# A change to a kernel

A Trainium2 kernel in raw Bass. Each change is traced through the code before it is run; then its result is given, and at the end why.

## The inputs

From the reference program:

~~~python
D_MODEL = 1024
BATCH = 1
SEQ = 256
DEPTH = 2
N_MEM = 256
EPS = 1e-6
ROPE_THETA = 10000.0
ATT_HEADS = 8
ATT_KV_HEADS = 2
ATT_HEAD_DIM = D_MODEL // ATT_HEADS
IDX_HEADS = 4
IDX_DIM = 64
TOPK_MAX = 256
Q_BLOCK = 128
GDN_HEADS = 8
GDN_DK = 128
GDN_DV = 128
CONV_K = 4
CHUNK = 64
XATT_HEADS = 4
XATT_HEAD_DIM = D_MODEL // XATT_HEADS
FF_DIM = -(-8 * D_MODEL // (3 * 256)) * 256
A_Q = ATT_HEADS * ATT_HEAD_DIM
A_KV = ATT_KV_HEADS * ATT_HEAD_DIM
I_Q = IDX_HEADS * IDX_DIM
I_K = IDX_DIM
I_W = IDX_HEADS
B_QK = GDN_HEADS * GDN_DK
B_V = GDN_HEADS * GDN_DV
B_QKV = 2 * B_QK + B_V
B_A = GDN_HEADS
B_B = GDN_HEADS
G_A = A_Q
G_B = B_V
IN_SPLITS = (A_Q, A_KV, A_KV, I_Q, I_K, I_W, B_QKV, B_A, B_B, G_A, G_B)
IN_COLS = A_Q + 2 * A_KV + I_Q + I_K + I_W + B_QKV + B_A + B_B + G_A + G_B
kernel_name = "hybrid_dsa_gdn_parallel_block"
_drawn_inputs = setup_inputs
def setup_inputs(seed: int = 0) -> dict:
    key = jax.random.key(seed)
    ks = jax.random.split(key, 24)
    f32 = jnp.float32
    def dense(k, shape, fan_in):
        return jax.random.normal(k, shape, f32) * (fan_in ** -0.5)
    def gain(k):
        return 1.0 + 0.02 * jax.random.normal(k, (DEPTH, D_MODEL), f32)
    x = jax.random.normal(ks[0], (BATCH, SEQ, D_MODEL), f32)
    mem = jax.random.normal(ks[1], (BATCH, N_MEM, D_MODEL), f32)
    offsets = jax.random.randint(ks[2], (BATCH, 1), 0, 1024, dtype=jnp.int32)
    positions = offsets + jnp.arange(SEQ, dtype=jnp.int32)[None, :]
    dt = jnp.exp(jax.random.uniform(ks[6], (DEPTH, GDN_HEADS), f32,
                                    jnp.log(0.001), jnp.log(0.1)))
    return {
        "x": x,
        "mem": mem,
        "positions": positions,
        "norm_mix_pre": gain(ks[3]),
        "w_in": dense(ks[4], (DEPTH, D_MODEL, IN_COLS), D_MODEL),
        "conv_w": 0.5 * jax.random.normal(ks[5], (DEPTH, CONV_K, B_QKV), f32),
        "a_log": jnp.log(jax.random.uniform(ks[7], (DEPTH, GDN_HEADS), f32, 1.0, 16.0)),
        "dt_bias": dt + jnp.log(-jnp.expm1(-dt)),
        "gdn_norm": 1.0 + 0.02 * jax.random.normal(ks[8], (DEPTH, GDN_DV), f32),
        "w_out": dense(ks[9], (DEPTH, A_Q, D_MODEL), A_Q),
        "norm_mix_post": gain(ks[10]),
        "norm_x_pre": gain(ks[11]),
        "norm_mem": gain(ks[12]),
        "w_xq": dense(ks[13], (DEPTH, D_MODEL, D_MODEL), D_MODEL),
        "w_xkv": dense(ks[14], (DEPTH, D_MODEL, 2 * D_MODEL), D_MODEL),
        "w_xo": dense(ks[15], (DEPTH, D_MODEL, D_MODEL), D_MODEL),
        "norm_x_post": gain(ks[16]),
        "norm_ffn_pre": gain(ks[17]),
        "w_gu": dense(ks[18], (DEPTH, D_MODEL, 2 * FF_DIM), D_MODEL),
        "w_down": dense(ks[19], (DEPTH, FF_DIM, D_MODEL), FF_DIM),
        "norm_ffn_post": gain(ks[20]),
    }
def setup_inputs(seed=0):
    import zlib
    import numpy as np
    out = dict(_drawn_inputs(seed))
    spreads = {}
    factors = {'norm_x_pre': 3.009, 'norm_x_post': 2.948, 'norm_ffn_post': 3.622}
    for name, (base, spread) in spreads.items():
        noise = np.random.default_rng([zlib.crc32(name.encode()), seed]).standard_normal(out[name].shape)
        drawn = base * np.exp(spread * noise) if base else spread * noise
        out[name] = __import__('jax').numpy.asarray(drawn.astype(out[name].dtype))
    for name, factor in factors.items():
        out[name] = (out[name] * factor).astype(out[name].dtype)
    return out
~~~

## The kernel

This version passes the check below. Parts that the changes do not touch are left out, as marked.

~~~python
from contextlib import ExitStack
import numpy as np
import concourse.bass as bass
from concourse import mybir
ALU = mybir.AluOpType
ACT = mybir.ActivationFunctionType
AX_X = mybir.AxisListType.X
F32 = mybir.dt.float32
F32R = mybir.dt.float32r
BF16 = mybir.dt.bfloat16
I32 = mybir.dt.int32
P = 128
D = 1024
KT = D // P
S = 256
TILES = S // P
# ... lines 17 to 20 left out
IDX_HEADS, IDX_DIM = 4, 64
TOPK = min(256, S // 4)
CONV_K = 4
G_HEADS = 8
# ... lines 25 to 35 left out
STREAM = (
    [("xk", i) for i in range(3)] + [("iq", 0), ("small", 0), ("k", 0), ("v", 0)]
    + [("q", i) for i in range(4)]
    + [("bk", i) for i in range(4)] + [("bq", i) for i in range(4)] + [("bv", i) for i in range(4)]
    + [("ga", i) for i in range(4)] + [("gb", i) for i in range(4)]
    + [("xk", 3), ("xv", 0)] + [("out", i) for i in range(4)] + [("xv", i) for i in range(1, 4)]
# ... lines 42 to 45 left out
HALVES = 2 * len(STREAM)
RAWS, HIGHS = 5, 4
# ... lines 48 to 58 left out
C_AFTER, C_UPTO, C_IDXBIAS, C_LEVEL = (N_FIRST + n * P for n in range(4))
N_CONST = C_LEVEL + 64 * len(LEVELS)
R_CONV, R_MEM, R_GDN, R_DT, R_ALOG = 0, 96, 104, 105, 113
N_PARAM = 121
# ... lines 63 to 72 left out
        self.marks, self.banks = {}, {}
        self.held = {}
        self.after = {}
        self.layer = 0
class Steps:
    def __init__(self, plan, sem, name):
        self.plan, self.sem, self.name, self.count = plan, sem, name, 0
    def mark(self, what):
        self.count += 1
        self.plan.marks[self.name, self.plan.layer, what] = self.count
        return 1
    def at(self, layer, what):
        return self.sem, self.plan.marks.get((self.name, layer, what), 1)
def program(nc, plan, x_in, mem_in, pos_in, weights, params, pre_gains, post_gains, consts, consts_b, m_dram, t_dram, out):
    with ExitStack() as ctx:
        top = [SBUF_START]
        def sb(name, cols, dt=F32, at=None, skip=0):
# ... lines 90 to 97 left out
        def steps(name):
            return Steps(plan, ctx.enter_context(nc.semaphore(name)), name)
        def sem(name):
            return ctx.enter_context(nc.semaphore(name))
# ... lines 102 to 111 left out
        param_t = sb("param", N_PARAM)
# ... lines 113 to 116 left out
        gates_t = sb("gates", 2 * D * TILES)
        conv_t = sb("conv", 3 * D * TILES)
        th_t = sb("th", 1024)
        sq_t = sb("sq", 1024)
# ... lines 121 to 133 left out
        gain_t = sb("post_gain", D, F32, rc_t)
# ... lines 135 to 137 left out
        psum = ctx.enter_context(nc.psum_tensor("psum", [P, 8, 512], F32))
# ... lines 139 to 144 left out
        y_parts = feat(y_high_t), feat(y_low_t)
# ... lines 146 to 148 left out
        rope = rope_t[:, :].rearrange("p (w t) -> p w t", w=4)
        ident = const_t[:, C_IDENT:C_IDENT + P]
        after = const_t[:, C_AFTER:C_AFTER + P]
        upto = const_t[:, C_UPTO:C_UPTO + P]
        idx_bias = const_t[:, C_IDXBIAS:C_IDXBIAS + P]
# ... lines 154 to 158 left out
        gates = gates_t[:, :].rearrange("p (k t) -> p k t", t=S)
        conv = conv_t[:, :].rearrange("p (k t) -> p k t", t=S)
        th = th_t[:, :].rearrange("p (b n) -> p b n", b=2)
        sq = sq_t[:, :].rearrange("p (b n) -> p b n", b=2)
        grp = lambda t: t[:, 0:2048].rearrange("p (g h n) -> p g h n", g=4, h=4)
        decay, attn, m_up = grp(decay_t), grp(attn_t), grp(m_t)
        xn = ra_t[:, :].rearrange("p (c d) -> p c d", c=TILES)
        idx_relu = ra_t[:, 0:1024].rearrange("p (h s) -> p h s", h=IDX_HEADS)
        idx_val = ra_t[:, 1024:1536].rearrange("p (c s) -> p c s", c=TILES)
        iq = rb_t[:, 0:512].rearrange("p (b t) -> p b t", b=2)
        ik = rb_t[:, 512:768]
# ... lines 170 to 178 left out
        g_after = vx_t[:, :].rearrange("p (c h n) -> p c h n", c=TILES, h=G_HEADS)
# ... lines 180 to 189 left out
        o_tok = grp(m_t)
# ... lines 191 to 201 left out
        ss, rs = tiny(2), tiny(2)
        ss2, rs2 = tiny(2), tiny(2)
# ... lines 204 to 210 stand in the diff
        ss_kq = tiny(32).rearrange("p (c b) -> p c b", c=TILES)
        rk, v_scale, d_k, m_scale, o_eps, k_scale0 = two(), two(), two(), two(), two(), tiny(8)
        half_gdn = tiny(1)
        spare = tiny(1)
        mx, nmx, psumr, pinv = (tiny(16).rearrange("p (c h) -> p c h", c=TILES) for _ in range(4))
# ... lines 216 to 226 left out
        slots = steps("slots")
        mem_high_ready, mem_low_ready = sem("mem_high_ready"), sem("mem_low_ready")
        dve_part, act_part = steps("dve_part"), steps("act_part")
# ... lines 230 to 232 left out
        pe_gdn = steps("pe_gdn")
# ... lines 234 to 236 left out
        act_copy = steps("act_copy")
        act_gate = steps("act_gate")
        act_conv = steps("act_conv")
        act_att = steps("act_att")
        act_gdn = steps("act_gdn")
        act_ff = steps("act_ff")
        dve_norm = steps("dve_norm")
        dve_rope = steps("dve_rope")
        dve_gate = steps("dve_gate")
        dve_idx = steps("dve_idx")
        dve_conv = steps("dve_conv")
        dve_att = steps("dve_att")
        dve_gdn = steps("dve_gdn")
        dve_ff = steps("dve_ff")
        pool_norm = steps("pool_norm")
# ... lines 252 to 258 stand in the diff
        def bank(what):
            return psum[:, plan.banks.get((plan.layer, what), 0), :]
# ... lines 261 to 266 left out
        def y_tile(c):
            return psum[:, 4 + 2 * c:6 + 2 * c, :].rearrange("p b n -> p (b n)")
        def cols(ap, n):
            m = ap.shape[-1]
            return ap.unsqueeze(2).broadcast_to([P, m, n])
        def heads(ap, m):
            return ap.unsqueeze(1).broadcast_to([P, m, ap.shape[-1]])
        def even(t, s):
            return t.rearrange("p h (b w c) -> p (h b) w c", w=2, c=s)[:, :, 0, :]
        def highs(act, done, upto):
            for n in range(done[0], min(upto, TOTAL)):
                act.wait_ge(raw_loaded[n % RAWS], 16 * (n // RAWS + 1))
                if n >= HIGHS:
                    act.wait_ge(slots.sem, n - HIGHS + 1)
                nc.scalar.activation(high[:, n % HIGHS, :], raw[:, n % RAWS, :], ACT.Copy).then_inc(high_ready, 1)
                done[0] = n + 1
        def lows(eng, done, upto, mine):
            for n in range(done[0], min(upto, TOTAL)):
                k = n % RAWS
                if mine(n):
                    eng.wait_ge(high_ready, n + 1)
# ... lines 288 to 304 stand in the diff
            sp.dma_start(mem_block(kx_t)[:, 0, :], mem_in[0:P]).then_inc(mem_loaded[0], 16)
            sp.dma_start(const_t[:, 0:N_FIRST], consts[:, 0:N_FIRST]).then_inc(consts_loaded, 16)
# ... lines 307 to 322 left out
        def _(pe):
            pe.wait_ge(consts_loaded, 16)
            for j in range(4):
                c, half = j // 2, j % 2
# ... lines 327 to 331 left out
            for layer in range(DEPTH):
# ... lines 333 to 336 left out
                def mark(done, what):
                    plan.after[layer, what] = used[0]
                    return done.mark(what)
                def claim(what, reader, banks=range(7)):
                    b = min(banks, key=lambda b: ((b - turn[0]) % 8))
                    turn[0] = (b + 1) % 8
                    if b in last:
                        pe.wait_ge(*last[b][0].at(layer, last[b][1]))
                    last[b] = reader
                    plan.banks[layer, what] = b
                    return psum[:, b, :]
# ... lines 348 to 380 left out
                def norm_transposes(which):
                    for c in range(TILES):
                        pe.wait_ge(*dve_norm.at(layer, ("xn", which, c)))
# ... lines 384 to 391 left out
                for i in range(2):
                    wide(("xk", i), mem_gain, (act_copy, ("xk", i)), range(4))
                norm_transposes("mix")
# ... lines 395 to 401 stand in the diff
                for c in range(TILES):
                    for k in range(KT):
                        mm = product(o[:, S + 20 * c:S + 20 * c + 20], pick(h, lambda t: t[:, k, c * P:(c + 1) * P]),
                                     pick(w, lambda t: t[:, k * P:k * P + 20]), k == 0, k == KT - 1)
                mm.then_inc(slots.sem, mark(slots, ("small", 0)))
# ... lines 407 to 417 left out
                wide(("q", 0), h, (dve_rope, ("q", 0)))
                pe.wait_ge(*dve_rope.at(layer, "iq"))
                pe.wait_ge(*dve_rope.at(layer, "ik"))
                for c in range(TILES):
# ... lines 422 to 428 stand in the diff
                                           ik[lo:lo + 64, 0:keys], start=True, stop=True)
                        mm.then_inc(pe_idx.sem, mark(pe_idx, what))
                for i in range(1, 4):
                    wide(("q", i), h, (dve_rope, ("q", i)))
                misc = psum[:, 7, :]
# ... lines 434 to 438 left out
                def gram(kind, g, other, banks):
# ... lines 440 to 442 left out
                    for i in range(4):
                        hd = 4 * hh + i
# ... lines 445 to 474 left out
                for c in range(TILES):
                    pe.wait_ge(*dve_idx.at(layer, ("bias", c)))
                    pe.wait_ge(*dve_rope.at(layer, ("q", 3)))
                    keys, n_h = (c + 1) * P, 4 // (c + 1)
                    for j in range(HEADS // n_h):
                        what = ("scores", c, j)
                        o = claim(what, (act_att, what))
                        for i in range(n_h):
                            hd = n_h * j + i
# ... lines 484 to 555 left out
                for s in LEVELS:
# ... lines 557 to 576 left out
                    for g in range(4):
# ... lines 578 to 582 left out
                        tr.then_inc(pe_gdn.sem, mark(pe_gdn, what))
                def solve(g):
                    what = ("solved", g)
                    o = claim(what, (dve_gdn, ("v_new", g)))
                    pe.wait_ge(*act_gdn.at(layer, ("t_up", LEVELS[-1], g)))
                    pe.wait_ge(*dve_gdn.at(layer, ("v_tok" if g < 2 else "rhs", g)))
                    for i in range(4):
                        mm = pe.matmul(o[:, i * P:(i + 1) * P], t_up[:, g, i, :], rhs[:, g, i, :], start=True, stop=True)
# ... lines 591 to 597 stand in the diff
                for g in range(2):
                    solve(g)
                for g in range(2):
# ... lines 601 to 606 left out
                    mm.then_inc(pe_gdn.sem, mark(pe_gdn, what))
                for g in range(2):
                    what = ("ks", g)
                    o = claim(what, (dve_gdn, what))
                    pe.wait_ge(*act_gdn.at(layer, ("state", g)))
                    for i in range(4):
                        hd = 4 * g + i
# ... lines 614 to 617 left out
                for g in range(2):
                    what = ("qs", g)
                    o = claim(what, (dve_gdn, what))
                    for i in range(4):
                        hd = 4 * g + i
                        mm = pe.matmul(o[:, i * P:(i + 1) * P], conv[:, 8 + hd, P:S], state[:, hd, :], start=True, stop=True)
                    mm.then_inc(pe_gdn.sem, mark(pe_gdn, what))
# ... lines 625 to 628 left out
                    read_out(g)
                pe.wait_ge(mem_high_ready, 4 * layer + 4)
# ... lines 631 to 637 stand in the diff
                    for i in range(2):
                        hd = 2 * j + i
                        for c in range(TILES):
                            tr = pe.transpose(o[:, i * S + c * P:i * S + (c + 1) * P], o_tok[:, 2 * c + hd // 4, hd % 4, :], ident)
                    tr.then_inc(pe_gdn.sem, mark(pe_gdn, what))
                def values(i):
                    if i % 2 == 0:
                        xv[i // 2] = [claim(("xv", c, i // 2), (act_copy, ("xv", c, i // 2)), (i + c,)) for c in range(TILES)]
# ... lines 646 to 659 stand in the diff
                norm_transposes("x")
                values(3)
                pe.wait_ge(*dve_part.at(layer, ("h_low", "x", 1, 1)))
                for i in range(4):
                    wide(("xq", i), h, (act_copy, ("xq", i)), range(4, 8))
                for c in range(TILES):
                    for j in range(2):
                        what = ("xs", c, j)
                        o = claim(what, (act_att, what), range(4))
                        pe.wait_ge(*act_copy.at(layer, ("xq", 2 * j + 1)))
                        for i in range(2):
                            hd = 2 * j + i
# ... lines 672 to 693 left out
                banks = y_banks("xo")
# ... lines 695 to 700 left out
                def down(i):
# ... lines 702 to 709 left out
                                mm.then_inc(pe_out.sem, mark(pe_out, "down"))
                        mm.then_inc(slots.sem, mark(slots, ("down", i) if k else (("down", i), "first")))
# ... lines 712 to 720 left out
        def _(act):
# ... lines 722 to 728 left out
            done = [0]
            highs(act, done, 1)
            for j in range(4):
                c, half = j // 2, j % 2
                act.wait_ge(mem_pe, j + 1)
                nc.scalar.activation(mem_feat[:, 4 * half:4 * half + 4, c * P:(c + 1) * P],
                                     psum[:, j, :].rearrange("p (k t) -> p k t", k=4), ACT.Copy).then_inc(mem_act, 1)
            def mem_highs(half):
                for k in range(4 * half, 4 * half + 4):
                    ins = nc.scalar.activation(mem_gain[0][:, k, :], mem_feat[:, k, :], ACT.Copy, scale=param_t[:, R_MEM + k:R_MEM + k + 1])
                ins.then_inc(mem_high_ready, 1)
# ... lines 740 to 743 left out
            highs(act, done, HIGHS)
            act.wait_ge(table, TABLE_STEPS)
            nc.scalar.activation(rope, angles, ACT.Sin).then_inc(tables_act, 1)
            act.wait_ge(mem_pool, 2 * TILES)
# ... lines 748 to 754 stand in the diff
                def load_pre_gain(row):
                    act.dma_start(pre_gain_t[:, :], pre_gains[layer * 3 + row:layer * 3 + row + 1, :].broadcast_to([P, D]))\
# ... lines 757 to 760 left out
                def h_highs(which):
                    for c in range(TILES):
                        for half in range(2):
# ... lines 764 to 766 left out
                            nc.scalar.activation(h[0][:, 4 * half:4 * half + 4, c * P:(c + 1) * P],
                                                 bank(what).rearrange("p (k t) -> p k t", k=4), ACT.Copy).then_inc(act_part.sem, act_part.mark(what))
# ... lines 769 to 805 left out
                def copy(out, src, producer, what, done, name, **kw):
                    high_parts(ahead(what, 3))
                    act.wait_ge(*producer.at(layer, what))
                    nc.scalar.activation(out, src, ACT.Copy, **kw).then_inc(done.sem, done.mark(name))
# ... lines 810 to 812 left out
                def keys_out(i):
                    copy(flat(kx[:, 2 * i:2 * i + 2, :]), bank(("xk", i)), slots, ("xk", i), act_copy, ("xk", i))
                keys_out(0)
                keys_out(1)
# ... lines 817 to 823 stand in the diff
                nc.scalar.activation(a_exp, param_t[:, R_ALOG:R_ALOG + 8], ACT.Exp).then_inc(act_gdn.sem, act_gdn.mark("a"))
                act.wait_ge(*dve_gate.at(layer, "abs"))
                nc.scalar.activation(ga_e, ga_abs, ACT.Exp, scale=-1.0).then_inc(act_gdn.sem, act_gdn.mark("e"))
                act.wait_ge(*dve_gate.at(layer, "w"))
                nc.scalar.activation(ga_ln, ga_w, ACT.Ln).then_inc(act_gdn.sem, act_gdn.mark("ln"))
                copy(flat(v_tok), bank(("v", 0)), slots, ("v", 0), act_copy, "v", scale=0.5)
                for c in range(TILES):
                    keys = (c + 1) * P
                    if c == 1:
                        act.wait_ge(*dve_idx.at(layer, ("score", 0)))
# ... lines 834 to 867 left out
                        .then_inc(act_conv.sem, act_conv.mark(("sq", j)))
# ... lines 869 to 877 left out
                for c in range(TILES):
                    keys, n_h = (c + 1) * P, 4 // (c + 1)
                    for j in range(HEADS // n_h):
                        high_parts(ahead(("scores", c, j), 3))
                        act.wait_ge(*dve_att.at(layer, ("max", c, j)))
                        for i in range(n_h):
                            hd = n_h * j + i
                            ins = nc.scalar.activation((p0, p1)[c][:, hd, :], bank(("scores", c, j))[:, i * keys:(i + 1) * keys], ACT.Exp,
# ... lines 886 to 903 left out
                def gate(part, i, block0):
# ... lines 905 to 924 left out
                for s in LEVELS:
                    for g in range(4):
                        copy(flat(t_up[:, g, :, :]), bank(("t_up", s, g)), pe_gdn, ("t_up", s, g), act_gdn, ("t_up", s, g))
                    if s in LEVELS:
                        mem_highs(s // 64)
                load_gain(0)
# ... lines 931 to 948 stand in the diff
                load_pre_gain(1)
# ... lines 950 to 953 left out
                for c in range(TILES):
                    for j in range(2):
                        high_parts(ahead(("xs", c, j), 3))
                        act.wait_ge(*dve_att.at(layer, ("xmax", c, j)))
                        for i in range(2):
                            hd = 2 * j + i
                            ins = nc.scalar.activation(px[:, c, hd, :], bank(("xs", c, j))[:, i * S:(i + 1) * S], ACT.Exp,
# ... lines 961 to 977 left out
                    nc.scalar.activation(th[:, i % 2, :], bank(("gate", i)), ACT.Tanh, scale=0.5).then_inc(act_ff.sem, act_ff.mark(("tanh", i)))
# ... lines 979 to 993 left out
        def _(pool):
            nc.gpsimd.memset(attn_t[:, :], 0.0).then_inc(zeros_ready, 1)
            pool.wait_ge(consts_loaded, 16)
            for c in range(TILES):
                pool.wait_ge(mem_act, c + 1)
                nc.gpsimd.tensor_tensor(rs[:, c:c + 1], ss[:, c:c + 1], eps_col, ALU.add).then_inc(mem_pool, 1)
# ... lines 1000 to 1007 stand in the diff
                    pool.wait_ge(*ready.at(layer, what))
                    nc.gpsimd.tensor_tensor(r, sums, more, ALU.add).then_inc(pool_norm.sem, pool_norm.mark(("mean", name)))
# ... lines 1010 to 1016 left out
                def postnorm(part, product):
# ... lines 1018 to 1022 left out
                                .then_inc(pool_norm.sem, pool_norm.mark(("half", part, c)))
                    for c in range(TILES):
                        low_parts(ahead(product, 2 if part == "mix" else 1))
                        if product != "down":
                            pool.wait_ge(*pool_norm.at(layer, ("half", part, c)))
# ... lines 1028 to 1034 left out
                for g in range(4):
                    c, hh = g // 2, g % 2
                    o = oscale[:, c, 4 * hh:4 * hh + 4]
# ... lines 1038 to 1055 stand in the diff
            dve.wait_ge(consts_loaded, 16)
            for c in range(TILES):
# ... lines 1058 to 1063 left out
            def then(ins):
                count[0] += 1
                ins.then_inc(table, 1)
# ... lines 1067 to 1076 left out
            def mem_lows(half, count):
                dve.wait_ge(mem_high_ready, count)
                for k in range(4 * half, 4 * half + 4):
                    ins = V.scalar_tensor_tensor(out=mem_gain[1][:, k, :], in0=mem_feat[:, k, :], scalar=param_t[:, R_MEM + k:R_MEM + k + 1],
                                                 in1=mem_gain[0][:, k, :].bitcast(F32), op0=ALU.mult, op1=ALU.subtract)
                ins.then_inc(mem_low_ready, 1)
            mem_lows(0, 1)
# ... lines 1084 to 1090 stand in the diff
            then(nc.vector.scalar_tensor_tensor(out=turns, in0=ang, scalar=-1.0, in1=ang, op0=ALU.mult, op1=ALU.max))
            then(nc.vector.tensor_scalar(angles[:, 0::2, :], turns.rearrange("p (n t) -> p n t", n=2), -1.0, PI / 2, ALU.mult, ALU.add))
# ... lines 1093 to 1098 left out
            for layer in range(DEPTH):
                plan.layer = layer
                def link(ins, done, name):
                    ins.then_inc(done.sem, done.mark(name))
                    dve.wait_ge(*done.at(layer, name))
                def prenorm(which, row):
                    dve.wait_ge(pre_loaded, 16 * (3 * layer + row + 1))
                    for c in range(TILES):
                        dve.wait_ge(*pool_norm.at(layer, ("pre", which, c)))
                        V.scalar_tensor_tensor(out=xn[:, c, :], in0=x[:, c, :], scalar=rs[:, c:c + 1], in1=pre_gain_t[:, :], op0=ALU.mult, op1=ALU.mult)\
                            .then_inc(dve_norm.sem, dve_norm.mark(("xn", which, c)))
                    for c in range(TILES):
                        for half in range(2):
                            what = ("h", which, c, half)
                            low_parts(ahead(what, 2))
                            dve.wait_ge(*act_part.at(layer, what))
                            to = slice(4 * half, 4 * half + 4), slice(c * P, (c + 1) * P)
                            V.tensor_tensor(h[1][:, to[0], to[1]], bank(what).rearrange("p (k t) -> p k t", k=4),
                                            h[0][:, to[0], to[1]].bitcast(F32), ALU.subtract).then_inc(dve_part.sem, dve_part.mark(("h_low", which, c, half)))
                def postnorm(part, product, row, final=False):
                    start = 0 if product == "down" else 512
                    if start:
                        low_parts(ahead((product, 1), 2))
# ... lines 1122 to 1139 stand in the diff
                        else:
                            ins.then_inc(dve_norm.sem, dve_norm.mark(("x", part, c)))
                            if part == "mix":
                                low_parts(ahead((product, LAST[product]), 3 + c))
                def rotate(what, key, out, blocks, cos, half, name, buf):
                    src = bank(key)[:, 0:blocks * S].rearrange("p (b t) -> p b t", b=blocks)
                    tmp = rope_tmp[:, buf, 0:blocks * S].rearrange("p (b t) -> p b t", b=blocks)
                    low_parts(ahead(key, 2))
                    dve.wait_ge(*slots.at(layer, key))
                    for lo in range(0, P, half):
                        o = lo ^ half
# ... lines 1151 to 1179 stand in the diff
                    rotate("q", ("q", i), q[:, 2 * i:2 * i + 2, :], 2, 0, 64, ("q", i), (i + 1) % 2)
                for c in range(TILES):
                    if c == 1:
                        low_parts(ahead(("logits", 0, 1), 5))
# ... lines 1184 to 1198 stand in the diff
                            rotate_q(2)
                            V.memset(spare, 0.0)
                        dve.drain()
                        V.max(top8, val)
# ... lines 1203 to 1242 left out
                for c in range(TILES):
                    keys, n_h = (c + 1) * P, 4 // (c + 1)
# ... lines 1245 to 1288 left out
                def eliminate(steps):
                    for k in steps:
# ... lines 1291 to 1295 left out
                        ins = V.tensor_tensor(rest, rest, tmp, ALU.subtract)
# ... lines 1297 to 1340 left out
                for g in range(2):
# ... lines 1342 to 1344 left out
                    V.tensor_tensor(rhs[:, 2 + g, :, :], rhs[:, 2 + g, :, :], pred, ALU.subtract).then_inc(dve_gdn.sem, dve_gdn.mark(("rhs", 2 + g)))
# ... lines 1346 to 1354 left out
                for g in range(4):
                    c, hh = g // 2, g % 2
                    s4 = slice(4 * hh, 4 * hh + 4)
# ... lines 1358 to 1365 stand in the diff
                    V.scalar_tensor_tensor(out=oscale[:, c, s4], in0=oss[:, c, s4], scalar=1.0 / DH, in1=o_eps[:, c, s4],
# ... lines 1367 to 1382 stand in the diff
                    low_parts(ahead(("xs", c, j), 2))
                    dve.wait_ge(*pe_x.at(layer, ("xs", c, j)))
                    row_max(bank(("xs", c, j)).rearrange("p (h s) -> p h s", h=2), c, 2 * j, 2, X_DH ** -0.5, ("xmax", c, j))
                def x_normalise(c, j):
                    dve.wait_ge(*act_att.at(layer, ("xs", c, j)))
# ... lines 1388 to 1391 left out
                for j in range(4):
                    low_parts(ahead(("ox", j), 2))
                    dve.wait_ge(*act_att.at(layer, ("ox", j)))
# ... lines 1395 to 1398 left out
                for i in range(FF_SLOTS):
                    low_parts(ahead(("gate", i), 2))
                    dve.wait_ge(*act_ff.at(layer, ("tanh", i)))
                    link(V.scalar_tensor_tensor(out=sq[:, i % 2, :], in0=th[:, i % 2, :], scalar=1.0, in1=bank(("gate", i)),
                                                op0=ALU.add, op1=ALU.mult), dve_ff, ("silu", i))
                    low_parts(ahead(("up", i), 2))
                    dve.wait_ge(*slots.at(layer, ("up", i)))
                    V.scalar_tensor_tensor(out=sq[:, i % 2, :], in0=sq[:, i % 2, :], scalar=0.5, in1=bank(("up", i)),
                                           op0=ALU.mult, op1=ALU.mult).then_inc(dve_ff.sem, dve_ff.mark(("ff", i)))
                    dve.wait_ge(*act_part.at(layer, ("ff", i)))
                    V.tensor_tensor(ff[1][:, i % 3, :, :].rearrange("p k t -> p (k t)"), sq[:, i % 2, :],
                                    ff[0][:, i % 3, :, :].rearrange("p k t -> p (k t)").bitcast(F32), ALU.subtract)\
                        .then_inc(dve_part.sem, dve_part.mark(("ff_low", i)))
# ... lines 1412 to 1418 stand in the diff
    return t[:, :].rearrange("p (c d) -> p c d", c=TILES)
def flat(ap):
    return ap.rearrange("p a b -> p (a b)")
# ... lines 1422 to 1442 left out
def lay_out(inputs):
    w = {k: np.asarray(v) for k, v in inputs.items()}
    stream = np.zeros((DEPTH, HALVES, P, HALF), np.float32)
    def blocks(m):
        return m.reshape(-1, P, m.shape[1]).transpose(1, 0, 2)
    for layer in range(DEPTH):
        w_in = w["w_in"][layer]
        part = lambda name: w_in[:, COL[name]:COL[name] + SIZES[name]]
# ... lines 1451 to 1472 left out
    for layer in range(DEPTH):
# ... lines 1474 to 1482 left out
    for layer in range(DEPTH):
# ... lines 1484 to 1495 left out
    plan = Plan()
    for _ in range(2):
# ... lines 1498 to 1505 left out
~~~

## The check

Each version is built for the chip and then run in the instruction-level simulator with its race detector on. The run must end, and the outputs must be finite and agree with the reference within bounds. A version can fail by a data race, a semaphore race, a deadlock, NaN or inf, wrong values, a read of memory that it has not written, or a refusal by the build. The simulator fills memory that was never written with NaN and refuses most reads of bytes that still belong to an earlier tile.

## Change 1, to the kernel above

~~~diff
--- before.py
+++ after.py
@@ -204,7 +204,9 @@
         ss2a, more = tiny(2), tiny(2)
         small = tiny(2 * 20).rearrange("p (c n) -> p c n", c=TILES)
         two = lambda: tiny(16).rearrange("p (c h) -> p c h", c=TILES)
-        ga_x, ga_abs, ga_e, ga_w, ga_ln, ga_t, ga_r, g_tok, beta = (two() for _ in range(9))
+        ga_abs, ga_w, ga_ln, ga_r, g_tok, beta = (two() for _ in range(6))
+        ga_x, ga_t, ga_e = (psum[:, 7, n:n + 16].rearrange("p (c h) -> p c h", c=TILES) for n in (64, 80, 96))
+        after_psum = psum[:, 7, P:2 * P]
         a_exp = tiny(8)
         top8 = tiny(8)
         e_last, e_cum = tiny(8), tiny(8)
@@ -252,7 +254,6 @@
         x_ready = sem("x_ready")
         table = sem("table")
         pool_gdn = steps("pool_gdn")
-        pool_part = steps("pool_part")
         pre_loaded = sem("pre_loaded")
         t_cleared, m_stored, m_gathered, t_scattered, t_loaded = (sem(n) for n in ("t_cleared", "m_stored", "m_gathered", "t_scattered", "t_loaded"))
         zeros_ready = sem("zeros_ready")
@@ -288,17 +289,20 @@
                     eng.tensor_tensor(low[:, k, :], raw[:, k, :], high[:, n % HIGHS, :].bitcast(F32), ALU.subtract).then_inc(low_ready[k], 1)
                 done[0] = n + 1
         def vector_low(n):
-            return n % 3 == 2
+            part, i = STREAM[n % HALVES // 2]
+            if n < 6:
+                return n % 3 == 2
+            if part in ("bk", "bq", "bv"):
+                return False
+            if part == "xk" and i < 3 or part == "xv" and i > 0 or (part, i) in (("xo", 3), ("gate", 0), ("up", 0)):
+                return True
+            return n % (2 if part in ("gate", "up", "down") else 4) == 1
         def pool_low(n):
             return not vector_low(n)
         def diagonal(dram, b):
             return bass.AP(dram.tensor, b * BLOCK * (MATS * P + 1), [[P, MATS], [MATS * P, BLOCK], [1, BLOCK]])
         def ahead(what, extra):
-            return plan.after.get((plan.layer, what), 0) + extra + HIGHS - 3
-        def y_low(eng, layer, done, j):
-            eng.wait_ge(*act_part.at(layer, ("y", j)))
-            eng.tensor_tensor(flat(y_parts[1][:, 2 * j:2 * j + 2, :]), flat(y[:, 2 * j:2 * j + 2, :]),
-                              flat(y_parts[0][:, 2 * j:2 * j + 2, :]).bitcast(F32), ALU.subtract).then_inc(done.sem, done.mark(("y_low", j)))
+            return plan.after.get((plan.layer, what), 0) + extra
         block = ctx.enter_context(nc.Block())
         @block.sync
         def _(sp):
@@ -395,7 +399,7 @@
                 wide(("xk", 2), mem_gain, (act_copy, ("xk", 2)), range(4))
                 pe.wait_ge(*dve_part.at(layer, ("h_low", "mix", 1, 1)))
                 wide(("iq", 0), h, (dve_rope, "iq"))
-                o = claim(("small", 0), (act_copy, "small"))
+                o = claim(("small", 0), (dve_gate, "x"))
                 n = HALF_AT["small", 0]
                 wide_half(o[:, 0:S], n, h).then_inc(slots.sem, mark(slots, "ik"))
                 w = weights_here(n + 1)
@@ -422,7 +426,7 @@
                     keys = (c + 1) * P
                     for odd in range(2):
                         what = ("logits", c, odd)
-                        o = claim(what, (act_att, what))
+                        o = claim(what, (dve_idx, ("score", c)) if odd else (act_att, what))
                         lo = 64 * odd
                         for b in range(2):
                             mm = pe.matmul(o[:, b * keys:(b + 1) * keys], iq[lo:lo + 64, b, c * P:(c + 1) * P],
@@ -591,7 +595,7 @@
                     mm.then_inc(pe_gdn.sem, mark(pe_gdn, what))
                 def read_out(g):
                     what = ("o", g)
-                    o = claim(what, (act_gdn, ("o", g)))
+                    o = claim(what, (dve_gdn if g >= 2 else act_gdn, ("o", g)))
                     for i in range(4):
                         mm = pe.matmul(o[:, i * P:(i + 1) * P], attn[:, g, i, :], v_new[:, g, i, :], start=True, stop=True)
                     mm.then_inc(pe_gdn.sem, mark(pe_gdn, what))
@@ -631,7 +635,7 @@
                 wide(("xk", 3), mem_gain, (act_copy, ("xk", 3)), range(4))
                 for j in range(G_HEADS // 2):
                     what = ("yb", j)
-                    o = claim(what, (dve_gdn, what), range(4, 8))
+                    o = claim(what, (dve_part, ("y_low", j)), ((4, 6, 5, 7)[j],))
                     if j % 2 == 0:
                         for g in (j // 2, 2 + j // 2):
                             pe.wait_ge(*dve_gdn.at(layer, ("o_norm", g)))
@@ -646,14 +650,14 @@
                     tall("xv", i, mem_gain, xv[i // 2])
                 xv = {}
                 values(0)
-                pe.wait_ge(*pool_part.at(layer, ("y_low", 1)))
-                y_banks = lambda part: [[claim((part, c, half), (dve_norm, ("x", part, c)), (4 + 2 * c + half,))
-                                         for c in range(TILES)] for half in range(2)]
-                banks = y_banks("out")
+                y_half = lambda part, half: [claim((part, c, half), (dve_norm, ("x", part, c)), (4 + 2 * c + half,)) for c in range(TILES)]
+                y_banks = lambda part: [y_half(part, half) for half in range(2)]
+                pe.wait_ge(*dve_part.at(layer, ("y_low", 1)))
+                banks = [y_half("out", 0)]
                 for i in range(4):
                     if i == 1:
-                        pe.wait_ge(*pool_part.at(layer, ("y_low", 2)))
                         pe.wait_ge(*dve_part.at(layer, ("y_low", 3)))
+                        banks.append(y_half("out", 1))
                     tall("out", i, y_parts, banks[i // 2])
                 values(1)
                 values(2)
@@ -748,7 +752,7 @@
             act.wait_ge(mem_act, TILES)
             for layer in range(DEPTH):
                 plan.layer = layer
-                high_parts = lambda upto: highs(act, done, upto)
+                high_parts = lambda upto: highs(act, done, upto + HIGHS - 3)
                 def square_x(which, c):
                     nc.scalar.activation(xn[:, c, :], x[:, c, :], ACT.Square, scale=D ** -0.5, accum_out=ss[:, c:c + 1])\
                         .then_inc(act_norm.sem, act_norm.mark(("ss", which, c)))
@@ -817,7 +821,7 @@
                 h_highs("mix")
                 keys_out(2)
                 high_parts(ahead(("small", 0), 3))
-                act.wait_ge(*dve_rope.at(layer, ("cos", "ik")))
+                act.wait_ge(*dve_rope.at(layer, "ik"))
                 copy(small, bank(("small", 0))[:, S:S + 40].rearrange("p (c n) -> p c n", c=TILES), slots, ("small", 0), act_copy, "small")
                 act.wait_ge(*act_copy.at(layer, "small"))
                 nc.scalar.activation(beta, small[:, :, 12:20], ACT.Tanh, scale=0.5).then_inc(act_gdn.sem, act_gdn.mark("beta"))
@@ -931,18 +935,19 @@
                 for g in range(2):
                     copy(flat(state[:, 4 * g:4 * g + 4, :]), bank(("state", g)), pe_gdn, ("state", g), act_gdn, ("state", g))
                 for g in range(4):
-                    copy(flat(o_tok[:, g, :, :]), bank(("o", g)), pe_gdn, ("o", g), act_gdn, ("o", g))
                     if g >= 2:
+                        high_parts(ahead(("o", g), 3))
                         act.wait_ge(*dve_gdn.at(layer, ("o", g)))
                         act.wait_ge(*dve_gdn.at(layer, ("oss", g - 2)))
                     else:
+                        copy(flat(o_tok[:, g, :, :]), bank(("o", g)), pe_gdn, ("o", g), act_gdn, ("o", g))
                         act.wait_ge(*act_gdn.at(layer, ("o", g)))
                         act.wait_ge(*dve_gdn.at(layer, ("rhs", 2 + g)))
                     nc.scalar.activation(th[:, g % 2, :], flat(o_tok[:, g, :, :]), ACT.Square).then_inc(act_gdn.sem, act_gdn.mark(("o_sq", g)))
                 keys_out(3)
                 for j in range(G_HEADS // 2):
                     act.wait_ge(*dve_gdn.at(layer, ("y", j)))
-                    nc.scalar.activation(flat(y_parts[0][:, 2 * j:2 * j + 2, :]), flat(y[:, 2 * j:2 * j + 2, :]), ACT.Copy)\
+                    nc.scalar.activation(flat(y_parts[0][:, 2 * j:2 * j + 2, :]), bank(("yb", j)), ACT.Copy)\
                         .then_inc(act_part.sem, act_part.mark(("y", j)))
                     if j == 1:
                         high_parts(ahead(("xk", 3), 4))
@@ -1000,8 +1005,8 @@
                 pool.wait_ge(mem_pool, 2 * c + 1)
                 nc.gpsimd.tensor_tensor(rs[:, c:c + 1], rs[:, c:c + 1], neghalf[:, 0:1], ALU.pow).then_inc(mem_pool, 1)
             done = [0]
-            low_parts = lambda upto: lows(nc.gpsimd, done, upto, pool_low)
-            low_parts(HIGHS)
+            low_parts = lambda upto: lows(nc.gpsimd, done, upto + HIGHS - 3, pool_low)
+            low_parts(3)
             for layer in range(DEPTH):
                 plan.layer = layer
                 def rsqrt(sums, r, ready, what, name, more=eps_col):
@@ -1038,18 +1043,14 @@
                     low_parts(ahead(("o", g), 2))
                     pool.wait_ge(*dve_gdn.at(layer, ("o_mean", g)))
                     nc.gpsimd.tensor_tensor(o, o, neghalf[:, 0:4], ALU.pow).then_inc(pool_gdn.sem, pool_gdn.mark(("o_scale", g)))
-                low_parts(ahead(("xk", 3), 3))
-                for j in range(3):
-                    y_low(pool, layer, pool_part, j)
-                    if j == 1:
-                        low_parts(ahead(("xk", 3), 4))
+                low_parts(ahead(("xk", 3), 4))
                 postnorm("mix", "out")
                 low_parts(ahead(("out", 3), 2))
                 prenorm("x", ("out", 3))
                 postnorm("x", "xo")
                 prenorm("ffn")
                 postnorm("ffn", "down")
-                low_parts((layer + 1) * HALVES + HIGHS)
+                low_parts((layer + 1) * HALVES + 3)
         @block.vector
         def _(dve):
             V = nc.vector
@@ -1084,7 +1085,7 @@
             mem_lows(1, 2)
             done = [0]
             low_parts = lambda upto: lows(V, done, upto, vector_low)
-            low_parts(HIGHS)
+            low_parts(3)
             then(nc.vector.tensor_scalar(ang, ang, PI_BELOW, -PI_BELOW, ALU.min, ALU.max))
             for n, sgn in enumerate((C_SGN_A, C_SGN_I)):
                 then(nc.vector.tensor_scalar(angles[:, 2 * n + 1, :], ang[:, n * S:(n + 1) * S], const_t[:, sgn:sgn + 1], None, ALU.mult))
@@ -1122,18 +1123,18 @@
                         dve.wait_ge(gain_loaded, 16 * (3 * layer + row + 1))
                         for c in range(TILES):
                             dve.wait_ge(*act_norm.at(layer, ("ss2a", part, c)))
-                            V.tensor_tensor(xn[:, c, 0:start], y_tile(c)[:, 0:start], gain_t[:, 0:start], ALU.mult)\
+                            V.tensor_tensor(y_tile(c)[:, 0:start], y_tile(c)[:, 0:start], gain_t[:, 0:start], ALU.mult)\
                                 .then_inc(dve_norm.sem, dve_norm.mark(("scaled_a", part, c)))
                     low_parts(ahead(product, 1))
                     if not start:
                         dve.wait_ge(gain_loaded, 16 * (3 * layer + row + 1))
                     for c in range(TILES):
                         dve.wait_ge(*act_norm.at(layer, ("ss2", part, c)))
-                        V.tensor_tensor(xn[:, c, start:D], y_tile(c)[:, start:D], gain_t[:, start:D], ALU.mult)\
+                        V.tensor_tensor(y_tile(c)[:, start:D], y_tile(c)[:, start:D], gain_t[:, start:D], ALU.mult)\
                             .then_inc(dve_norm.sem, dve_norm.mark(("scaled", part, c)))
                         dve.wait_ge(*dve_norm.at(layer, ("scaled", part, c)))
                         dve.wait_ge(*pool_norm.at(layer, ("post", part, c)))
-                        ins = V.scalar_tensor_tensor(out=x[:, c, :], in0=xn[:, c, :], scalar=rs2[:, c:c + 1], in1=x[:, c, :],
+                        ins = V.scalar_tensor_tensor(out=x[:, c, :], in0=y_tile(c), scalar=rs2[:, c:c + 1], in1=x[:, c, :],
                                                      op0=ALU.mult, op1=ALU.add)
                         if final:
                             ins.then_inc(x_ready, 1)
@@ -1151,29 +1152,31 @@
                         V.tensor_tensor(tmp[lo:lo + half], src[o:o + half],
                                         rope[o:o + half, cos + 1, :].unsqueeze(1).broadcast_to([half, blocks, S]), ALU.mult)\
                             .then_inc(dve_rope.sem, dve_rope.mark(("partner", name, lo)))
-                    link(V.tensor_tensor(out, src, heads(rope[:, cos, :], blocks), ALU.mult), dve_rope, ("cos", name))
-                    link(V.tensor_tensor(out, out, tmp, ALU.add), dve_rope, name)
+                    link(V.tensor_tensor(src, src, heads(rope[:, cos, :], blocks), ALU.mult), dve_rope, ("cos", name))
+                    link(V.tensor_tensor(out, src, tmp, ALU.add), dve_rope, name)
                 prenorm("mix", 0)
                 dve.wait_ge(tables_act, 1)
                 rotate("iq", ("iq", 0), iq, 2, 2, 32, "iq", 0)
                 rotate("ik", ("small", 0), ik.unsqueeze(1), 1, 2, 32, "ik", 1)
+                link(V.tensor_copy(after_psum, after), dve_gate, "after")
                 dve.wait_ge(*act_copy.at(layer, "small"))
-                link(V.tensor_tensor(ga_x, small[:, :, 4:12], heads(param_t[:, R_DT:R_DT + 8], TILES), ALU.add), dve_gate, "x")
-                link(V.scalar_tensor_tensor(out=ga_abs, in0=ga_x, scalar=-1.0, in1=ga_x, op0=ALU.mult, op1=ALU.max), dve_gate, "abs")
+                link(V.tensor_tensor(ga_x, bank(("small", 0))[:, S:S + 40].rearrange("p (c n) -> p c n", c=TILES)[:, :, 4:12], heads(param_t[:, R_DT:R_DT + 8], TILES), ALU.add), dve_gate, "x")
+                link(V.tensor_scalar(ga_abs, ga_x, -1.0, None, ALU.mult), dve_gate, "minus")
+                link(V.tensor_tensor(ga_abs, ga_x, ga_abs, ALU.max), dve_gate, "abs")
                 dve.wait_ge(*act_gdn.at(layer, "e"))
                 link(V.tensor_scalar(ga_w, ga_e, 1.0, None, ALU.add), dve_gate, "w")
                 link(V.scalar_tensor_tensor(out=ga_t, in0=ga_w, scalar=-1.0, in1=ga_e, op0=ALU.add, op1=ALU.subtract), dve_gate, "t")
                 link(V.reciprocal(ga_r, ga_w), dve_gate, "r")
                 link(V.tensor_tensor(ga_t, ga_t, ga_r, ALU.mult), dve_gate, "t2")
                 dve.wait_ge(*act_gdn.at(layer, "ln"))
-                link(V.tensor_tensor(ga_t, ga_ln, ga_t, ALU.subtract), dve_gate, "log1p")
-                link(V.scalar_tensor_tensor(out=ga_t, in0=ga_x, scalar=0.0, in1=ga_t, op0=ALU.max, op1=ALU.add), dve_gate, "softplus")
+                link(V.tensor_tensor(ga_ln, ga_ln, ga_t, ALU.subtract), dve_gate, "log1p")
+                link(V.scalar_tensor_tensor(out=ga_t, in0=ga_x, scalar=0.0, in1=ga_ln, op0=ALU.max, op1=ALU.add), dve_gate, "softplus")
                 link(V.scalar_tensor_tensor(out=g_tok, in0=ga_t, scalar=-1.0, in1=heads(a_exp, TILES), op0=ALU.mult, op1=ALU.mult), dve_gate, "g")
+                for c in range(TILES):
+                    V.tensor_tensor(g_after[:, c, :, :], heads(after_psum, G_HEADS), cols(g_tok[:, c, :], P), ALU.mult)\
+                        .then_inc(dve_gate.sem, dve_gate.mark(("g_after", c)))
                 link(V.tensor_scalar(beta, beta, 0.5, 0.5, ALU.mult, ALU.add), dve_gate, "beta")
                 V.tensor_scalar(half_gdn, param_t[:, R_GDN:R_GDN + 1], 0.5, None, ALU.mult).then_inc(dve_gate.sem, dve_gate.mark("half_gdn"))
-                for c in range(TILES):
-                    V.tensor_tensor(g_after[:, c, :, :], heads(after, G_HEADS), cols(g_tok[:, c, :], P), ALU.mult)\
-                        .then_inc(dve_gate.sem, dve_gate.mark(("g_after", c)))
                 rotate("k", ("k", 0), kT, 2, 0, 64, "k", 0)
                 rotate("q0", ("q", 0), q[:, 0:2, :], 2, 0, 64, ("q", 0), 1)
                 def rotate_q(i):
@@ -1184,15 +1187,16 @@
                         rotate_q(1)
                     keys = (c + 1) * P
                     val = idx_val[:, c, 0:keys]
-                    diag = idx_val[:, c, c * P:(c + 1) * P]
                     low_parts(ahead(("logits", c, 1), 2))
                     dve.wait_ge(*act_att.at(layer, ("logits", c, 0)))
                     dve.wait_ge(*act_att.at(layer, ("logits", c, 1)))
-                    link(V.tensor_scalar(val, idx_relu[:, 0, 0:keys], small[:, c, 0:1], None, ALU.mult), dve_idx, ("w0", c))
+                    acc = bank(("logits", c, 1))[:, 0:keys]
+                    acc_diag = acc[:, c * P:(c + 1) * P]
+                    link(V.tensor_scalar(acc, idx_relu[:, 0, 0:keys], small[:, c, 0:1], None, ALU.mult), dve_idx, ("w0", c))
+                    link(V.tensor_tensor(acc_diag, acc_diag, idx_bias, ALU.add), dve_idx, ("future", c))
                     for hd in range(1, IDX_HEADS):
-                        link(V.scalar_tensor_tensor(out=val, in0=idx_relu[:, hd, 0:keys], scalar=small[:, c, hd:hd + 1], in1=val,
+                        link(V.scalar_tensor_tensor(out=val if hd == 3 else acc, in0=idx_relu[:, hd, 0:keys], scalar=small[:, c, hd:hd + 1], in1=acc,
                                                     op0=ALU.mult, op1=ALU.add), dve_idx, ("score", c) if hd == 3 else ("w", c, hd))
-                    V.tensor_tensor(diag, diag, idx_bias, ALU.add)
                     for n in range(TOPK // 8):
                         low_parts(min(ahead(("logits", 0, 1), 2 + (14 * c + n) * 2 // 5), ahead(("bk", 1), 3)))
                         if c == 1 and n == 4:
@@ -1358,8 +1362,8 @@
                     if g == 3:
                         o_norm(0)
                     if g >= 2:
-                        dve.wait_ge(*act_gdn.at(layer, ("o", g)))
-                        V.tensor_tensor(flat(o_tok[:, g, :, :]), flat(o_tok[:, g, :, :]), sq[:, g % 2, :], ALU.add)\
+                        dve.wait_ge(*pe_gdn.at(layer, ("o", g)))
+                        V.tensor_tensor(flat(o_tok[:, g, :, :]), bank(("o", g)), sq[:, g % 2, :], ALU.add)\
                             .then_inc(dve_gdn.sem, dve_gdn.mark(("o", g)))
                     dve.wait_ge(*act_gdn.at(layer, ("o_sq", g)))
                     link(V.tensor_reduce(oss[:, c, s4], th[:, g % 2, :].rearrange("p (h n) -> p h n", h=4), AX_X, ALU.add), dve_gdn, ("oss", g))
@@ -1367,16 +1371,22 @@
                                            op0=ALU.mult, op1=ALU.add).then_inc(dve_gdn.sem, dve_gdn.mark(("o_mean", g)))
                 for g in (2, 1, 3):
                     o_norm(g)
+                def y_low(j):
+                    dve.wait_ge(*act_part.at(layer, ("y", j)))
+                    V.tensor_tensor(flat(y_parts[1][:, 2 * j:2 * j + 2, :]), bank(("yb", j)),
+                                    flat(y_parts[0][:, 2 * j:2 * j + 2, :]).bitcast(F32), ALU.subtract).then_inc(dve_part.sem, dve_part.mark(("y_low", j)))
                 for j in range(G_HEADS // 2):
                     low_parts(ahead(("yb", j), 2))
                     dve.wait_ge(*pe_gdn.at(layer, ("yb", j)))
                     dve.wait_ge(*act_gate.at(layer, ("gb", j)))
-                    link(V.scalar_tensor_tensor(out=th[:, j % 2, :], in0=flat(gates[:, 8 + 2 * j:10 + 2 * j, :]), scalar=1.0,
-                                                in1=bank(("yb", j)), op0=ALU.add, op1=ALU.mult), dve_gdn, ("yb", j))
-                    y2 = flat(y[:, 2 * j:2 * j + 2, :])
-                    V.scalar_tensor_tensor(out=y2, in0=th[:, j % 2, :], scalar=half_gdn, in1=y2, op0=ALU.mult, op1=ALU.add)\
+                    o = bank(("yb", j))
+                    link(V.scalar_tensor_tensor(out=o, in0=flat(gates[:, 8 + 2 * j:10 + 2 * j, :]), scalar=1.0,
+                                                in1=o, op0=ALU.add, op1=ALU.mult), dve_gdn, ("yb", j))
+                    V.scalar_tensor_tensor(out=o, in0=o, scalar=half_gdn, in1=flat(y[:, 2 * j:2 * j + 2, :]), op0=ALU.mult, op1=ALU.add)\
                         .then_inc(dve_gdn.sem, dve_gdn.mark(("y", j)))
-                y_low(dve, layer, dve_part, 3)
+                    if j >= 1:
+                        y_low(j - 1)
+                y_low(3)
                 postnorm("mix", "out", 0)
                 prenorm("x", 1)
                 def x_max(c, j):
@@ -1412,7 +1422,7 @@
                     if i in (3, 4):
                         mem_lows(i - 3, 4 * layer + i + 2)
                 postnorm("ffn", "down", 2, final=True)
-                low_parts((layer + 1) * HALVES + HIGHS)
+                low_parts((layer + 1) * HALVES + 3)
 CONV_SLOTS = [(part, i) for part in ("bk", "bq", "bv") for i in range(4)]
 LAST = {"out": 3, "xo": 3, "down": FF_SLOTS - 1}
 def mem_block(t):
~~~

### Trace

1. The hunks, in order.
- Tiny tiles: `ga_x`, `ga_t`, `ga_e` move to PSUM bank 7, columns 64 to 111. `after_psum` is bank 7, columns 128 to 255.
- `pool_part` is removed, and `vector_low` redistributes the low halves. `ahead` loses `HIGHS - 3`, which ACT and Pool add back in their lambdas while DVE does not.
- PE: `small` is released by `(dve_gate, "x")`, odd logits by `("score", c)`, `o` for g >= 2 by DVE, and `yb` by `y_low` in banks 4, 6, 5, 7. The `out` banks are claimed in two halves.
- ACT: `small` waits for `"ik"`, the `o` copies for g >= 2 go, and `y_parts[0]` is read from the `yb` bank.
- Pool: its `y_low` loop goes.
- DVE: `postnorm`, `rotate`, the gate chain, the index score, the `o` addition and `yb` work in PSUM.

2. Does any VectorE instruction take two PSUM tensors? The Trainium skill's PSUM page says that the second would read as zeros.
- Gate chain: "x" has bank `small` with `param_t`. "minus" has only `ga_x`, "abs" has `ga_x` with SBUF `ga_abs`, and "t" has SBUF `ga_w` with `ga_e`. "t2" has `ga_t` with `ga_r`, "log1p" has `ga_ln` with `ga_t`, "softplus" has `ga_x` with `ga_ln`, and "g" has `ga_t` with `a_exp`. One PSUM input each.
- `g_after` pairs `after_psum` with `g_tok`. `rotate` pairs `src` with `rope`, then with `tmp`. The score pairs `acc` with `idx_relu` or `idx_bias`.
- `postnorm` pairs `y_tile` with `gain_t`, then with `x`. `yb` pairs `o` with `gates`, then `y`. `y_low` pairs the bank with `y_parts[0]`.
All are fp32 and none runs on Pool. Splitting "abs" into two avoids reading `ga_x` twice.

3. Who else touches bank 7 during the gate chain? ACT writes `ga_e` after `dve_gate.at(layer, "abs")`, and DVE's next bank 7 access follows `act_gdn.at(layer, "e")`. The `Ln` reads and writes SBUF only.
PE writes `misc = psum[:, 7, :]`; its own waits are left out. It stands after q1 to q3. From q0 in bank b, the four logits and q1, q2 take the other six of the seven default banks, so q3 returns to b and waits for `(dve_rope, ("q", 0))`. DVE issues that rotation after `g_after`, the last reader of `after_psum`. This rests on `wide` claiming one bank from the default range, which the printed calls suggest. On that reading PE is held off bank 7.
Among the earlier users, the previous layer's `down` in bank 7 is last read by DVE itself, after ACT's `ss2`.

4. The `small` bank. `rotate("ik")` now writes `src` and reads it again in the last addition. ACT's copy waits for `"ik"`, the end of that chain, so there is no DVE–ACT collision. DVE then waits for `act_copy` "small" before reading from within columns S to S+39, and the claim waits for "x", which follows both readers.

5. `rotate` in place: the partner products read `src`, then "cos" overwrites it. It is the same engine, a read followed by a write; the VectorE page has the next op start only after the pipe empties, and its warning concerns reads of fresh writes. The last addition reads fresh `src` and `tmp`, and `link` on "cos" waits for a count later than both partner marks.

6. Index score, c = 0: `keys` = 128. Both ACT logits waits precede the first write to `acc`. Chain: w0, future, hd 1, hd 2 into `acc`, hd 3 into `val`, all linked. At c = 1 `acc_diag` is columns 128 to 255 of 256. Adding the bias earlier leaves masked entries masked.
Could the later release deadlock? Bank (logits, 0, 1) is seven claims before its next user. DVE needs only q1 before score 1, and q1 to q3 reuse the banks of k, v and q0. No cycle.

7. `o` for g = 2, 3: DVE waits for `pe_gdn` `("o", g)`, adds bank and `sq` into `o_tok`, and marks `("o", g)`, the claim's reader. ACT squares after that mark. The removed copy's streaming is replaced by `high_parts(ahead(("o", g), 3))`.

8. `yb`, j = 0: bank 4. DVE scales (linked), adds `y`, marks `("y", 0)`. ACT reads the bank into `y_parts[0]`. DVE meanwhile works in bank 6, then runs `y_low(0)` after `act_part` `("y", 0)`. j = 2 uses bank 5 and j = 3 bank 7, with `y_low(3)` after the loop. Half 0 of `out` claims banks 4 and 6, whose readers are `y_low` 0 and 1; half 1 claims 5 and 7, readers 2 and 3. `banks[1]` is appended at i = 1, before i = 2 uses it. `y` itself stays unwritten here, and only `y_parts` feeds PE.

9. `postnorm` in place. `scaled_a` writes banks 4, 6 after `ss2a`; PE is then in 5, 7. The final read of the whole `y_tile(c)` waits for "scaled", a later count than "scaled_a". DVE's `c = 0` banks differ from those ACT squares for c = 1. ACT's exact slices are left out; the name and the half split fit.

10. Does DVE, one half less ahead, issue its lows in time? Numbering halves: iq 6–7, small 8–9, k 10–11, v 12–13, q 14–21, xk3 62–63, xv0 64–65, out 66–73, xv1–3 74–79.
- 9: iq gives 8 + 2 = 10, enough. 13: k gives 14. 17: q0 gives 18. 21: the wait before q1 uses 16 + 5 = 21, and `rotate_q(2)` gives 22.
- 65: `yb` gives 66. 69: `(out, 1)` gives 72. 73: the `product` call gives 75 if that key is marked like "down".
- 74–77: 3 + c gives 78; 78, 79: h x gives 80. Half 79 needs 76 slots freed, and DVE issued the lows for 74, 75 already.
- Layer 1: the end call covers three halves and prenorm covers the rest, 4 + 2 = 6. ACT's `keys_out(1)` needs the fourth; the squares that `h_highs` depends on must precede it, as line 817 follows directly.
The conv and gate-phase calls are left out. The printed points show no cycle.

11. Remaining: low slot reuse is still guarded by `high_ready`, which ACT raises only after `slots`. Each half belongs to exactly one of the two engines, as `pool_low` is the negation. Space shrinks.

12. No printed line yields a fault. The riskiest access is `after_psum` and the gate values in bank 7 against PE's `misc`; q3's claim on `(dve_rope, ("q", 0))` orders it. The left-out streaming calls carry a smaller deadlock risk. The forecast is a pass.

Verdict before the run: it passes the check (chance of passing: 82 in 100).

### Result

The version failed with a data race.

~~~text
RaceCondition: Single-core race (core 0)
WRITE(psum) without proper synchronization with prior op READ(psum) which is DVE instruction #35, but this WRITE is only synchronized with DVE instructions through #33.
Prior Instruction I-11834 : DVE TensorTensor wait:S[slots]>=8 out=[dt.float32@sb_region_c_73_set:[[1024, 32], [1, 512]]] in=[dt.float32@psum_set+131584:[[4096, 32], [1, 512]], dt.float32@sb_rope_tables_56_set+33536:[[1024, 32], [0, 2], [1, 256]]] op=AluOpType.mult  update:S[dve_rope]++1
Current Instruction I-11838 : DVE TensorTensor out=[dt.float32@psum_set+512:[[4096, 128], [1, 512]]] in=[dt.float32@psum_set+512:[[4096, 128], [1, 512]], dt.float32@sb_rope_tables_56_set+512:[[1024, 128], [0, 2], [1, 256]]] op=AluOpType.mult  update:S[dve_rope]++1
~~~

## Trying a fix

The current instruction, I-11838, is the "cos" product of `rotate("iq", ...)`: it writes all 128 partitions of `src` in PSUM. The prior one, I-11834 (DVE #35), is the first partner product. Its offset 131584 is 32 * 4096 + 512, so it reads `src[32:64]` into `tmp[0:32]`. The write is synchronised only through #33. Four partner products (half = 32) precede "cos" with no wait. Before the change "cos" wrote `out`, so both only read `src`; `link(V.tensor_tensor(src, src, ...` created the write after read, which step 5 left to the pipeline. DVE must wait for the last partner mark, `P - half`, before that line. Inside `rotate` this also covers ik, k and q. The other printed in-place PSUM writes follow linked or waited accesses.

~~~diff
--- before.py
+++ after.py
@@ -1153,4 +1153,5 @@
                                         rope[o:o + half, cos + 1, :].unsqueeze(1).broadcast_to([half, blocks, S]), ALU.mult)\
                             .then_inc(dve_rope.sem, dve_rope.mark(("partner", name, lo)))
+                    dve.wait_ge(*dve_rope.at(layer, ("partner", name, P - half)))
                     link(V.tensor_tensor(src, src, heads(rope[:, cos, :], blocks), ALU.mult), dve_rope, ("cos", name))
                     link(V.tensor_tensor(out, src, tmp, ALU.add), dve_rope, name)
~~~

The last partner has `lo` = 96 for half 32 and 64 for half 64, both `P - half`, and its mark is the highest of the partner marks. The wait therefore covers every earlier read of `src`. It waits only on DVE work already issued, so it adds no cycle, no mark and no space. The remaining risk is a fault this one hid: the streaming order, bank 7 against `misc`, or a left-out reader of a moved tile. These printed orders look sound. Chance of passing: 80 in 100.

The patched version passed the check.

The run confirms the cause: with the wait on the mark `P - half` the version passes, though it was not run on a chip. The patch cures the fault. It keeps the in-place rotation and orders "cos" after the partner products by a semaphore wait. No other printed place needs mending. The run shows no fault in the left-out streaming calls or in the order of `misc`.

## Why change 1 failed

The deciding rule is the checker's: by the message, DVE's own queue order does not count for a read followed by a write. Something must make DVE wait until the read is complete: a semaphore wait that covers it, or a drain such as the kernel's `dve.drain()` before `V.max(top8, val)`. Before the change "cos" wrote `out` in SBUF, so no instruction of `rotate` overwrote `src`. The `link` on "cos" waits only after that write.

On a chip, the Trainium skill's Vector engine model makes this "cos" product held: its PSUM input starts in quadrant 0, while the last partner (lo = 96) read from quadrant 2. It would start after all earlier Vector instructions, so the reported pair is likely harmless (not run). With half = 64 the last partner also reads from quadrant 0, and the page does not settle that case.

The trace in hindsight. Step 5 went wrong. It reached the place, "the partner products read `src`, then "cos" overwrites it", and closed it on the pipe emptying between ops. The same Vector engine page warns that a next op that is not held starts earlier, and the held rule was not worked out. Nor was it asked whether the checker accepts queue order for a read followed by a write.

The printed code showed the gap: no `dve.wait_ge` stands between the partner products and the "cos" line. The wait on "cos" that step 5 cited comes after the overwrite, so it protects only the final addition. The patched version puts the missing wait there.

Step 5 also spoke of "both partner marks". With half = 32, for `iq` and `ik`, there are four; only half = 64 gives two. Step 12 said "No printed line yields a fault", which is false, and forecast a pass. It ranked `after_psum` as the riskiest access, yet the in-place rotation was the new write that no wait ordered after its earlier readers.

To carry over. When a change turns an operation in place, list the earlier instructions on the same engine that still read the buffer, and require a semaphore wait that covers them, or a drain, before the overwrite; a wait after the overwrite does not order it.
